# A change to a kernel

A Trainium2 kernel in Tile for eight cores. Each change is traced through the code before it is run; then its result is given, and at the end why.

## The inputs

From the reference program:

~~~python
D_MODEL = 2048
BATCH = 1
SEQ = 256
DEPTH = 2
CTX_LEN = 256
GRID_W = 64
Q_BLOCK = 128
ROPE_THETA = 10000.0
EPS = 1e-6
GQA_HEADS = 8
GQA_KV_HEADS = 2
GQA_GROUP = GQA_HEADS // GQA_KV_HEADS
GQA_HEAD_DIM = 128
GQA_WIDTH = GQA_HEADS * GQA_HEAD_DIM
MLA_HEADS = 8
MLA_NOPE_DIM = 128
MLA_ROPE_DIM = 64
MLA_QK_DIM = MLA_NOPE_DIM + MLA_ROPE_DIM
MLA_V_DIM = 128
MLA_Q_RANK = 512
MLA_KV_RANK = 512
MLA_WIDTH = MLA_HEADS * MLA_V_DIM
D_MIX = GQA_WIDTH + MLA_WIDTH
IN_SIZES = (GQA_WIDTH, GQA_KV_HEADS * GQA_HEAD_DIM, GQA_KV_HEADS * GQA_HEAD_DIM, GQA_WIDTH,
            MLA_Q_RANK, MLA_KV_RANK, MLA_ROPE_DIM, MLA_WIDTH)
D_IN = GQA_WIDTH + 2 * GQA_KV_HEADS * GQA_HEAD_DIM + GQA_WIDTH + MLA_Q_RANK + MLA_KV_RANK + MLA_ROPE_DIM + MLA_WIDTH
kernel_name = "hybrid_gqa_mla_prefix_dit"
_drawn_inputs = setup_float32
def setup_float32(seed: int = 0) -> dict:
    key = jax.random.key(0)
    ks = jax.random.split(key, 16)
    f = jnp.float32
    nrm = lambda k, shape, s: jax.random.normal(k, shape, f) * s
    return {
        "x": nrm(ks[0], (BATCH, SEQ, D_MODEL), 1.0),
        "c": nrm(ks[1], (BATCH, D_MODEL), 1.0),
        "ctx": nrm(ks[2], (BATCH, CTX_LEN, D_MODEL), 1.0),
        "c_ctx": nrm(ks[3], (D_MODEL,), 1.0),
        "w_ada": nrm(ks[4], (DEPTH, D_MODEL, 3 * D_MODEL), 0.5 * D_MODEL ** -0.5),
        "b_ada": nrm(ks[5], (DEPTH, 3 * D_MODEL), 0.01),
        "norm_g": 1.0 + nrm(ks[6], (DEPTH, D_MODEL), 0.02),
        "w_in": nrm(ks[7], (DEPTH, D_MODEL, D_IN), D_MODEL ** -0.5),
        "q_gain": 1.0 + nrm(ks[8], (DEPTH, GQA_HEAD_DIM), 0.02),
        "k_gain": 1.0 + nrm(ks[9], (DEPTH, GQA_HEAD_DIM), 0.02),
        "cq_gain": 1.0 + nrm(ks[10], (DEPTH, MLA_Q_RANK), 0.02),
        "ckv_gain": 1.0 + nrm(ks[11], (DEPTH, MLA_KV_RANK), 0.02),
        "w_uq": nrm(ks[12], (DEPTH, MLA_Q_RANK, MLA_HEADS * MLA_QK_DIM), MLA_Q_RANK ** -0.5),
        "w_ukv": nrm(ks[13], (DEPTH, MLA_KV_RANK, MLA_HEADS * (MLA_NOPE_DIM + MLA_V_DIM)), MLA_KV_RANK ** -0.5),
        "w_out": nrm(ks[14], (DEPTH, D_MIX, D_MODEL), D_MIX ** -0.5),
        "final_g": 1.0 + nrm(ks[15], (D_MODEL,), 0.02),
    }
def setup_float32(seed=0):
    import zlib
    import numpy as np
    out = dict(_drawn_inputs(seed))
    spreads = {}
    factors = {'ctx': 3.851,
     'b_ada': 8.0,
     'norm_g': 8.0,
     'q_gain': 8.0,
     'k_gain': 8.0,
     'cq_gain': 8.0,
     'ckv_gain': 8.0,
     'w_uq': 3.664,
     'final_g': 2.746}
    for name, (base, spread) in spreads.items():
        noise = np.random.default_rng([zlib.crc32(name.encode()), seed]).standard_normal(out[name].shape)
        drawn = base * np.exp(spread * noise) if base else spread * noise
        out[name] = __import__('jax').numpy.asarray(drawn.astype(out[name].dtype))
    for name, factor in factors.items():
        out[name] = (out[name] * factor).astype(out[name].dtype)
    return out
def setup_inputs():
    return {k: jnp.asarray(v).astype(jnp.bfloat16) for k, v in setup_float32(0).items()}
~~~

## The kernel

This version passes the check below. Parts that the changes do not touch are left out, as marked.

~~~python
from contextlib import ExitStack
import numpy as np
import concourse.bass as bass
from concourse import mybir
F32 = mybir.dt.float32
F32R = mybir.dt.float32r
F16 = mybir.dt.float16
BF16 = mybir.dt.bfloat16
AF = mybir.ActivationFunctionType
ALU = mybir.AluOpType
AX = mybir.AxisListType
D = 2048
EPS = 1e-6
KT = D // 128
GRID_W = 64
OFF_Q, OFF_KV, OFF_G, OFF_C, OFF_KR, OFF_M = 0, 1024, 1536, 2560, 3584, 3648
def input_shard_spec():
    return {}
def _rope_tables(rot_dim, n=256):
    rows = n // GRID_W
    row = np.repeat(np.arange(rows, dtype=np.float64), GRID_W)
    col = np.tile(np.arange(GRID_W, dtype=np.float64), rows)
    nf = rot_dim // 4
    inv = 10000.0 ** (-np.arange(nf, dtype=np.float64) / nf)
    ang = np.concatenate([row[:, None] * inv[None], col[:, None] * inv[None]], axis=-1)
    cos, sin = np.cos(ang).T, np.sin(ang).T
    return (
        np.concatenate([cos, cos], 0).astype(np.float32),
        np.concatenate([-sin, sin], 0).astype(np.float32),
    )
def _swap(n):
    m = np.zeros((n, n), np.float32)
    h = n // 2
    for i in range(n):
        m[i, (i + h) % n] = 1.0
    return m
def kernel(tc, ins, outs):
    nc = tc.nc
    out = outs[0]
    V, S, PE, G = nc.vector, nc.scalar, nc.tensor, nc.gpsimd
    pid = nc.partition_id()
    half = pid // 4
    with ExitStack() as es:
# ... lines 44 to 46 left out
        wk = es.enter_context(tc.sbuf_pool(name="wk", bufs=1))
# ... lines 48 to 50 left out
        pat = es.enter_context(tc.psum_pool(name="pat", bufs=2))
        pbs = es.enter_context(tc.psum_pool(name="pbs", bufs=1))
        def mmp(shape, name="mm"):
            return pmm.tile(shape, F32, name=name, tag="mm")
        def ssp(shape, name="ss"):
            return pss.tile(shape, F32, name=name, tag="ss")
        def atp(shape, name="at"):
            return pat.tile(shape, F32, name=name, tag="at")
        ada_all = [big.tile([128, 8, 8], F32, name=f"ada_all{l}") for l in range(2)]
        c_all = big.tile([128, 8, 2, 512], F16, name="c_all")
        cs_all = big.tile([8, 512], F32R, name="cs_all")
        kv_all = big.tile([128, 8, 2, 320], F16, name="kv_all")
        y_all = [[big.tile([128, 8, 256], F16, name=f"y_all{j}{hd}") for hd in range(2)] for j in range(2)]
        h_full = big.tile([128, 2, 16, 256], F16, name="h_full")
        x_all = [h_full[:, j, :, :].rearrange("p (r b) f -> p r (b f)", b=2) for j in range(2)]
        xs_all = [big.tile([8, 256], F32R, name=f"xs_all{j}") for j in range(2)]
        f_all = [y_all[0][t][:] for t in range(2)]
        fs_all = [big.tile([128, 8, 1], F32, name=f"fs_all{t}") for t in range(2)]
# ... lines 69 to 73 left out
        def send(pairs):
            sem = next(sems)
            tot = 0
            for dst, src, pat_ in pairs:
                tot += cc.remote_dma_broadcast_einops(dst, src, remote_sem=sem, repeat=pat_)
            cc.wait_inc(sem, tot, acquire=[d for d, _, _ in pairs])
        ET = mybir.EngineType
        ms = tc.manual_schedule(engines={ET.PE, ET.Activation, ET.DVE})
        ms.__enter__()
        c_sb = const.tile([128, 2, 16], BF16, name="c_sb")
# ... lines 84 to 96 left out
        def compact(tab):
            t3 = tab.reshape(tab.shape[0], GRID_W and 4, GRID_W)
            h = tab.shape[0] // 2
            nf = h // 2
            r, c = np.ones((tab.shape[0], 4), np.float32), np.ones((tab.shape[0], GRID_W), np.float32)
            for o in (0, h):
                r[o:o + nf] = t3[o:o + nf, :, 0]
                c[o + nf:o + h] = t3[o + nf:o + h, 0, :]
            return np.concatenate([r, c], 1)
        def packed(parts, name, eng):
# ... lines 107 to 112 left out
            t = const.tile(list(arr.shape), F32, name=name)
# ... lines 114 to 119 left out
        row1 = const.tile([20, 128], BF16, name="row1")
        row2 = const.tile([9, 256], BF16, name="row2")
        x_t = [big.tile([128, D], BF16, name=f"x_t{t}", tag=f"x_t{t}") for t in range(4)]
        def load_x(t):
            src = ins["ctx"][0, t * 128:(t + 1) * 128, :] if t < 2 else ins["x"][0, (t - 2) * 128:(t - 1) * 128, :]
            nc.sync.dma_start(out=x_t[t][:], in_=src)
# ... lines 126 to 136 left out
        def gate(t):
            if gates["src"] is not None:
                (S.copy if gates.get("act") else G.tensor_copy)(t[0:1, 0, 0:1], gates["src"])
            return t
        def load_ada(l, which, ws):
            wa = ins["w_ada"][l, :, :].rearrange("(p k) (s c) -> p k s c", k=16, s=3)
            for s in which:
                if s == 2:
                    ws[s] = []
                    for hh in range(2):
                        t = gate(big.tile([128, 8, 256], BF16, name=f"wgate{l}{hh}", tag=f"x_t{2 + hh}"))
# ... lines 148 to 150 left out
                t = gate(wpool.tile([128, 16, 256], BF16, name=f"wada{s}_{l}", tag=f"wada{s}"))
# ... lines 152 to 154 left out
        def load_win(l, names, d):
# ... lines 156 to 164 left out
            for nm in names:
                off, n = shapes[nm]
                t = gate(wpool.tile([128, 16, n], BF16, name=f"w{nm}{l}", tag=f"w{nm}"))
# ... lines 168 to 170 left out
        def load_mla(l):
            a = gate(wpool.tile([128, 4, 192], BF16, name=f"wuq{l}", tag="wuq"))
            nc.sync.dma_start(out=a[:], in_=ins["w_uq"][l, :, :].rearrange("(k p) n -> p k n", p=128)[:, :, bass.ds(pid * 192, 192)])
            b = gate(wpool.tile([128, 4, 256], BF16, name=f"wukv{l}", tag="wukv"))
            nc.sync.dma_start(out=b[:], in_=ins["w_ukv"][l, :, :].rearrange("(k p) n -> p k n", p=128)[:, :, bass.ds(pid * 256, 256)])
            return a, b
        def load_wout(l):
            ts = []
            for hd in range(2):
                t = gate(big.tile([128, 8, 256], BF16, name=f"wout{l}{hd}", tag=f"x_t{hd}"))
                nc.sync.dma_start(out=t[:], in_=ins["w_out"][l, hd * 1024:(hd + 1) * 1024, :].rearrange("(k p) n -> p k n", p=128)[:, :, bass.ds(pid * 256, 256)])
                ts.append(t)
            return ts
        wada0 = load_ada(0, (1,), {})
        load_ada(0, (0,), wada0)
        ident = const.tile([128, 128], BF16, name="ident")
        V.tensor_copy(ident[:], identf)
        ident16 = const.tile([128, 128], F16, name="ident16")
        V.tensor_copy(ident16[:], identf)
        onesb = const.tile([128, 128], BF16, name="onesb")
        V.memset(onesb[:], 1.0)
        onesf = const.tile([128, 128], F32, name="onesf")
        V.memset(onesf[:], 1.0)
        onesr = const.tile([128, 128], F32R, name="onesr")
        V.tensor_copy(onesr[:], onesf[:])
        onesD = const.tile([8, 128], F32R, name="onesD")
        V.tensor_scalar(onesD[:], onesf[0:8, :], 1.0 / D, None, op0=ALU.mult)
        sel = const.tile([8, 2, 128], F32R, name="selr")
        G.tensor_copy(sel[:], sel_[0:8, :].rearrange("p (s o) -> p s o", o=1).to_broadcast([8, 2, 128]))
        swap = const.tile([128, 128], F32, name="swap")
        swap64t = const.tile([64, 64], F32, name="swap64")
        for h_ in range(2):
            G.tensor_copy(swap[:, h_ * 64:(h_ + 1) * 64], identf[:, (1 - h_) * 64:(2 - h_) * 64])
            G.tensor_copy(swap64t[:, h_ * 32:(h_ + 1) * 32], identf[0:64, (1 - h_) * 32:(2 - h_) * 32])
        swap128, swap64 = swap[:], swap64t[:]
        tabs_ = []
        for i_, n_ in enumerate((128, 128, 64, 64)):
            t = const.tile([n_, 256], F32, name=f"tab{i_}")
# ... lines 209 to 214 left out
        epst = const.tile([128, 1], F32, name="epst")
# ... lines 216 to 219 left out
        sil = const.tile([128, 3, 32], F32, name="sil")
# ... lines 221 to 225 left out
        sce = const.tile([128, 16, 2, 2], F16, name="sce")
# ... lines 227 to 229 left out
        col2 = const.tile([128, 2, 9], F32, name="col2")
        def col2_mm():
            colp = atp([128, 64], "colp")
            for b in range(2):
                PE.matmul(colp[:, b * 9:(b + 1) * 9], row2[:, b * 128:(b + 1) * 128], ident[0:9, 0:9], start=True, stop=True)
            V.tensor_copy(col2[:], colp[:, 0:18].rearrange("p (b n) -> p b n", b=2))
            V.tensor_scalar(col2[:, :, 1:6:3], col2[:, :, 1:6:3], 1.0, None, op0=ALU.add)
        sce_t = {"t": sce}
        gbc = const.tile([128, 2, 256], F32, name="gbc")
        def bcast(i, col):
            gbp = atp([128, 256], "gbp")
            for b in range(2):
                dgg = wk.tile([128, 128], F32R, name="dgg", tag="f1kr", bufs=2)
                V.tensor_scalar(dgg[:], identf, col(b), None, op0=ALU.mult)
                PE.matmul(gbp[:, b * 128:(b + 1) * 128], onesr[:], dgg[:], start=True, stop=True)
            V.tensor_copy(gbc[:, i, :], gbp[:])
        def ada_part(s, ws):
            return ada_part2(ada_part1(s, ws, atp([128, 2, 4], "adap")))
        def ada_part1(s, ws, ps):
            for b in range(2):
                for k in range(16):
                    w_ = ws[s][:, k, :] if s < 2 else ws[s][k // 8][:, k % 8, :]
                    PE.matmul(ps[:, b, :], w_[:, b * 128:(b + 1) * 128], sce_t["t"][:, k, :, :].rearrange("p h j -> p (h j)"), start=(k == 0), stop=(k == 15))
            return ps
        def ada_part2(ps):
            sb = sm.tile([128, 2, 4], F32, name="adas", tag="adas")
            V.tensor_copy(sb[:], ps[:])
            return sb
        s_own = [None, None]
        def ada_sc(l, ws, pss_=None):
            msg = msg0 if l == 0 else const.tile([128, 2, 2, 2], F32, name=f"ada_msg{l}")
            for s, o in ((0, 1), (1, 0)):
                p = ada_part(s, ws) if pss_ is None else pss_[s]
                for b in range(2):
                    V.scalar_tensor_tensor(msg[:, b, o, :], p[:, b, 0:2], col2[:, b, l * 3 + s:l * 3 + s + 1], p[:, b, 2:4], op0=ALU.add, op1=ALU.add)
                    if s == 1:
                        V.tensor_scalar(msg[:, b, o, :], msg[:, b, o, :], col2[:, b, 6 + l:7 + l], None, op0=ALU.mult)
            s_own[l] = msg
            send([(ada_all[l][:], msg[:].rearrange("p b s j -> p (b s j)"), "R p f -> S p R f")])
        def ada_gate(l, ps):
            t = const.tile([128, 2, 2], F32, name=f"gate{l}")
            p = ada_part2(ps)
            for b in range(2):
                V.scalar_tensor_tensor(t[:, b, :], p[:, b, 0:2], col2[:, b, l * 3 + 2:l * 3 + 3], p[:, b, 2:4], op0=ALU.add, op1=ALU.add)
            return t
        msg0 = const.tile([128, 2, 2, 2], F32, name="ada_msg0")
        s_own[0] = msg0
        gates["src"] = None
        xo = big.tile([128, 4, 256], BF16, name="xo")
        def aview(l):
            return ada_all[l][:].rearrange("p r (b s j) -> p (r b) s j", b=2, s=2)
        def shift_cols(l, late=None):
            t = const.tile([128, 16, 2, 2], F16, name=f"shf{l}")
            if late is not None:
                S.copy(t[0:1, 0, 0, 0:1], late)
            a = aview(l)[:, :, 1, :]
            S.copy(t[:, :, 0, :], a)
            V.tensor_tensor(t[:, :, 1, :], a, t[:, :, 0, :], op=ALU.subtract)
            return t
        def rstd_into(r, ps, scale=1.0, pw=-0.5):
            S.activation(r, ps, AF.Ln, scale=scale, bias=epst[:])
            S.activation(r, r, AF.Exp, scale=pw)
        rbc = big.tile([128, 2, 256], F32, name="rbc")
        rflat = rbc[:].rearrange("p j f -> p (j f)")
        xlo = big.tile([128, 2, 16, 256], BF16, name="xlo", tag="xlo")
        h16 = xlo[:].bitcast(F16)
        def xt(t, eng):
            j, tt = t // 2, t % 2
            for k4 in range(4):
                ps = (mmp if k4 % 2 else ssp)([128, 4, 128], "xtp")
                for kk in range(4):
                    k = k4 * 4 + kk
                    PE.matmul(ps[:, kk, :], x_t[t][:, k * 128:(k + 1) * 128], ident[:], start=True, stop=True)
                dst = xlo[:, j, k4 * 4:k4 * 4 + 4, tt * 128:(tt + 1) * 128]
                (S.copy if eng[k4] == "S" else V.tensor_copy)(dst, ps[:])
        ssq = const.tile([128, 4], F32, name="ssq")
        ssqs = [ssq[:, t:t + 1] for t in range(4)]
        def rows_stat(t):
            junk = y_all[t // 2][t % 2][:].rearrange("p k f -> p (k f)")
            S.activation(junk, x_t[t][:], AF.Square, accum_out=ssqs[t])
# ... lines 310 to 322 left out
        krt = const.tile([64, 2, 64], F32, name="krt")
# ... lines 324 to 328 left out
        asp = const.tile([128, 4, 16, 2], F32, name="asp")
# ... lines 330 to 333 left out
        def hk(E, k):
            for s_, dst in ((2, lambda k: h_full[:, :, k, :]), (3, hlo)):
                for j in range(2):
                    o, i, c_ = dst(k)[:, j, :], xlo[:, j, k, :], asp[:, s_, k, j:j + 1]
                    if E is S:
                        S.activation(o, i, AF.Copy, scale=c_)
                    else:
                        E.tensor_scalar(o, i, c_, None, op0=ALU.mult)
        hls = {}
        def hlo(k):
            i = k // 4
            if i not in hls:
                hls[i] = big.tile([128, 2, 4, 256], F16, name=f"hl{i}", tag=f"x_t{i}")
            return hls[i][:, :, k % 4, :]
        def h16k(E, k):
            for j in range(2):
                o, i, c_ = h16[:, j, k, :], xlo[:, j, k, :], a0[:, k, 0, j:j + 1]
                if E is S:
                    S.activation(o, i, AF.Copy, scale=c_)
                else:
                    E.tensor_scalar(o, i, c_, None, op0=ALU.mult)
        def rstd_dg(ts):
            for t in ts:
                dg = wk.tile([128, 128], F32, name="dg", tag="f1k", bufs=4)
                V.tensor_scalar(dg[:], identf, ssqs[t], None, op0=ALU.mult)
                dgs[t] = dg
        def rstd_mm(ts):
            if "rp" not in hold:
                hold["rp"] = atp([128, 512], "rxp")
            for t in ts:
                PE.matmul(hold["rp"][:, t * 128:(t + 1) * 128], onesf[:], dgs[t][:], start=True, stop=True)
        dgs = {}
        hold = {}
        flag = const.tile([128, 3], F32, name="flag")
        G.tensor_copy(flag[:], flag_.rearrange("p (r f) -> p r f", f=3)[:, bass.ds(pid, 1), :].squeeze(1))
        kg = const.tile([128, 2], F32, name="kg")
        cose = const.tile([128, 256], F32, name="cose")
        G.tensor_scalar(cose[:], cos128, 1.0, flag[:, 2:3], op0=ALU.subtract, op1=ALU.mult)
        col1 = const.tile([128, 24], F32, name="col1")
        def col1_mm():
            colq = atp([128, 24], "colq")
            PE.matmul(colq[:, 0:20], row1[:], ident[0:20, 0:20], start=True, stop=True)
            V.tensor_copy(col1[:, 0:20], colq[:, 0:20])
            PE.matmul(colq[:, 20:24], swap128, col1[:, 0:4], start=True, stop=True)
            V.tensor_copy(col1[:, 20:24], colq[:, 20:24])
            V.tensor_scalar(kg[:], col1[:, 2:4], 1.0, flag[:, 1:2], op0=ALU.subtract, op1=ALU.mult)
            V.tensor_scalar(kg[:], kg[:], 1.0, None, op0=ALU.add)
        def make_tabs(l):
            qt = const.tile([128, 2, 256], F32, name=f"qtab{l}", tag="qtab")
            kt = const.tile([128, 2, 256], F32, name=f"ktab{l}", tag="ktab")
            cg = const.tile([128, 1], F32, name=f"cgain{l}")
            V.tensor_copy(cg[:], col1[:, bass.ds(pid + half * 4 + (4 + 4 * l), 1)])
            E = G if l == 0 else V
            E.tensor_scalar(kt[:, 0, :], cose[:], 1.0, kg[:, l:l + 1], op0=ALU.add, op1=ALU.mult)
            E.tensor_scalar(kt[:, 1, :], sin128, flag[:, 2:3], col1[:, 22 + l:23 + l], op0=ALU.mult, op1=ALU.mult)
            E.tensor_scalar(qt[:, 0, :], cos128, col1[:, l:l + 1], None, op0=ALU.mult)
            E.tensor_scalar(qt[:, 1, :], sin128, col1[:, 20 + l:21 + l], None, op0=ALU.mult)
            return qt, kt, cg
        swr = const.tile([128, 128], F32R, name="swr")
        G.tensor_copy(swr[:], swap128)
        kvm = const.tile([128, 2, 320], F16, name="kvm")
        G.memset(kvm[64:128, :, 256:320], 0.0)
        def biases(bsum, win, shf, pb, names):
            ids = []
            for nm in names:
                i = ("c", "kv", "kr", "q", "g", "m").index(nm)
                ids.append(i)
                m = 64 if nm == "kr" else 128
                for k in range(KT):
                    PE.matmul(pb[:m, i, :], win[nm][:, k, :m], shf[:, k, :, :].rearrange("p h j -> p (h j)"), start=(k == 0), stop=(k == KT - 1))
            for m, lo_, hi_ in ((128, 0, 2), (64, 2, 3), (128, 3, 6)):
                g_ = [i for i in ids if lo_ <= i < hi_]
                if not g_:
                    continue
                lo_, hi_ = g_[0], g_[-1] + 1
                braw = sm.tile([128, 6, 4], F32, name="braw", tag="braw", bufs=2)
                V.tensor_copy(braw[:m, lo_:hi_, :], pb[:m, lo_:hi_, :])
                V.tensor_tensor(bsum[:m, lo_:hi_, :], braw[:m, lo_:hi_, 0:2], braw[:m, lo_:hi_, 2:4], op=ALU.add)
        win1 = {}
        bsum0 = const.tile([128, 6, 2], F32, name="bsum0")
        bsum1 = const.tile([128, 6, 2], F32, name="bsum1")
        xT = big.tile([128, 2, 512], F32, name="xT")
        xn = big.tile([128, 2, 256], F32, name="xn")
        def jv(ap):
            return ap.rearrange("p (j f) -> p j f", f=256)
# ... lines 419 to 422 left out
        class Layer:
            def __init__(L, l, win, bsum, tabs):
                L.l, L.win, L.bsum = l, win, bsum
                L.qtab, L.ktab, L.cgain = tabs
                L.lo = 0 if l == 0 else 256
                L.nq = 512 - L.lo
                L.hl = l == 0
                L.nhl = 2 if L.hl else 1
                L.tok_q = lambda h, k: h[:, l:2, k, :]
                L.cm = wk.tile([128, 2, 512], F16, name="cm", tag="cm")
                L.gs = {}
                L.PT = {}
                L.ym = [[wk.tile([128, 256], F16, name=f"ym{j}{hd}", tag=f"ym{j}{hd}") for hd in range(2)] for j in range(2)]
            def buf(L, i):
                if L.hl:
                    return h_full[:].bitcast(F32).rearrange("p j k f -> p (j k f)")[:, i * 512:(i + 1) * 512]
                if "scr" not in hold:
                    hold["scr"] = big.tile([128, 8, 512], F32, name="scr", tag="xlo")
                return hold["scr"][:, i, :]
            def gemm(L, ps, nm, tok, src, ks=range(KT), first=True, last=True):
                m = 64 if nm == "kr" else 128
                for k in ks:
                    PE.matmul(ps, L.win[nm][:, k, :m], tok(src, k), start=(first and k == 0), stop=(last and k == KT - 1))
            def gate_mm(L, nm, ks):
                if nm not in L.gs:
                    L.gs[nm] = (mmp if nm == "m" else ssp)([128, 512], "gp")
                L.gemm(jv(L.gs[nm][:, :L.nq]), nm, L.tok_q, h16 if L.hl else h_full, ks)
            def gate_pre(L, nm, b0):
                V.tensor_tensor(L.buf(b0)[:, L.lo:], L.gs[nm][:, :L.nq], rflat[:, L.lo:], op=ALU.mult)
            def gate_neg(L, nm="gm"):
                if "nb" not in L.__dict__:
                    L.nb = sm.tile([128, 2, 2], F32, name="gnb", tag="gnb", bufs=1)
                for n_ in nm:
                    i = "gm".index(n_)
                    V.tensor_scalar(L.nb[:, i, :], L.bsum[:, 4 + i, :], -1.0, None, op0=ALU.mult)
            def gate_act1(L, nm, b0, b1):
                gu, ge = L.buf(b0), L.buf(b1)
                for j in range(L.l, 2):
                    js = slice(j * 256, (j + 1) * 256)
                    S.activation(ge[:, js], gu[:, js], AF.Exp, scale=-1.0, bias=L.nb[:, "gm".index(nm), j:j + 1])
            def gate_act2(L, nm, b0, b1):
                ge = L.buf(b1)
                S.activation(ge[:, L.lo:], ge[:, L.lo:], AF.Ln, bias=onesf[:, 0:1])
                S.activation(ge[:, L.lo:], ge[:, L.lo:], AF.Exp, scale=-1.0)
            def gate_fin(L, nm, b0, b1):
                t = wk.tile([128, 512], F16, name="gs" + nm, tag="gs" + nm)
                for j in range(L.l, 2):
                    js = slice(j * 256, (j + 1) * 256)
                    V.scalar_tensor_tensor(t[:, js], L.buf(b0)[:, js], L.bsum[:, 4 + "gm".index(nm), j:j + 1], L.buf(b1)[:, js], op0=ALU.add, op1=ALU.mult)
                L.gs[nm] = t
            def c_pre(L):
                L.U = wk.tile([128, 512], F32, name="U", tag="f2k", bufs=4)
                L.csq = wk.tile([128, 512], F32R, name="csq", tag="f2k", bufs=4)
                L.bcg = sm.tile([128, 2], F32, name="bcg", tag="bcg", bufs=1)
                V.tensor_scalar(L.bcg[:], L.bsum[:, 0, :], L.cgain[:], None, op0=ALU.mult)
            def c_evacj(L, j):
                js = slice(j * 256, (j + 1) * 256)
                V.tensor_tensor(L.U[:, js], L.cp[:, js], rflat[:, js], op=ALU.mult)
                S.activation(L.cm[:, 0, js], L.U[:, js], AF.Identity, scale=L.cgain[:], bias=L.bcg[:, j:j + 1])
                L.c_sq((j,))
            def c_sq(L, jj=(0, 1)):
                for j in jj:
                    js = slice(j * 256, (j + 1) * 256)
                    S.activation(L.csq[:, js], L.U[:, js], AF.Square, bias=L.bsum[:, 0, j:j + 1])
            def c_lo(L):
                for j in range(2):
                    js = slice(j * 256, (j + 1) * 256)
                    lo_ = wk.tile([128, 256], F32, name="clo", tag="f1k", bufs=4)
                    V.tensor_scalar(lo_[:], L.U[:, js], L.cgain[:], L.bcg[:, j:j + 1], op0=ALU.mult, op1=ALU.add)
                    V.tensor_tensor(L.cm[:, 1, js], lo_[:], L.cm[:, 0, js], op=ALU.subtract)
            def c_evac1(L):
                L.c_pre()
                V.tensor_tensor(L.U[:], L.cp[:], rflat, op=ALU.mult)
                for j in range(2):
                    js = slice(j * 256, (j + 1) * 256)
                    S.activation(L.cm[:, 0, js], L.U[:, js], AF.Identity, scale=L.cgain[:], bias=L.bcg[:, j:j + 1])
                L.c_sq()
                L.c_lo()
            def c_send(L):
                csp = atp([128, 512], "csp") if L.hl else pbs.tile([128, 512], F32, name="csp", tag="pb")
                PE.matmul(csp[0:1, :], onesr[:, 0:1], L.csq[:], start=True, stop=True)
                csr = wk.tile([1, 512], F32R, name="csr", tag="f2k", bufs=4)
                S.copy(csr[:], csp[0:1, :])
                send([
                    (c_all[:, :, 0:L.nhl, :], L.cm[:, 0:L.nhl, :], "R p h f -> S p R h f"),
                    (cs_all[:], csr[:], "R p f -> S (R p) f"),
                ])
            def kv_evac1(L):
                ku = L.ku = wk.tile([128, 256], F32 if L.hl else F32R, name="ku", tag="f1k" if L.hl else "f1kr", bufs=4 if L.hl else 2)
                V.tensor_tensor(ku[:], L.kvp[:], rbc[:, bass.ds(half, 1), :].squeeze(1), op=ALU.mult)
                V.tensor_scalar(ku[:], ku[:], L.bsum[:, 1, bass.ds(half, 1)], None, op0=ALU.add)
                L.ksq = wk.tile([128, 256], F32R, name="ksq", tag="f1kr", bufs=2)
                S.activation(L.ksq[:], ku[:], AF.Square)
                kru = L.kru = wk.tile([128, 64], F32, name="kru", tag="kru")
                V.tensor_tensor(kru[:64, :], L.krp[:64, :], rflat[:64, bass.ds(pid * 64, 64)], op=ALU.mult)
                V.tensor_scalar(kru[:64, :], kru[:64, :], L.bsum[:64, 2, bass.ds(half, 1)], None, op0=ALU.add)
            def kv_mid(L):
                L.kst = atp([128, 256], "kst")
                PE.matmul(L.kst[:], onesr[:], L.ksq[:], start=True, stop=True)
                L.krot = atp([128, 320], "krot")
                PE.matmul(L.krot[:, 0:256], swap128 if L.hl else swr[:], L.ku[:], start=True, stop=True)
                PE.matmul(L.krot[:64, 256:320], swap64, L.kru[:64, :], start=True, stop=True)
            def kv_evac2(L):
                ku, kru = L.ku, L.kru
                krs = wk.tile([128, 256], F32, name="krs", tag="f1k", bufs=4)
                rstd_into(krs[:], L.kst[:], scale=1.0 / 128, pw=flag[:, 0:1])
                V.tensor_tensor(ku[:], ku[:], L.ktab[:, 0, :], op=ALU.mult)
                kt2 = wk.tile([128, 256], F32, name="kt2", tag="f1k", bufs=4)
                V.tensor_tensor(kt2[:], L.krot[:, 0:256], L.ktab[:, 1, :], op=ALU.mult)
                V.tensor_tensor(ku[:], ku[:], kt2[:], op=ALU.add)
                krt2 = wk.tile([128, 64], F32, name="krt2", tag="krt2")
                V.tensor_tensor(kru[:64, :], kru[:64, :], krt[:, 0, :], op=ALU.mult)
                V.tensor_tensor(krt2[:64, :], L.krot[:64, 256:320], krt[:, 1, :], op=ALU.mult)
                if L.hl:
                    V.tensor_tensor(ku[:], ku[:], krs[:], op=ALU.mult)
                    S.copy(kvm[:, 0, 0:256], ku[:])
                    V.tensor_tensor(kru[:64, :], kru[:64, :], krt2[:64, :], op=ALU.add)
                    S.copy(kvm[:64, 0, 256:320], kru[:64, :])
                    V.tensor_tensor(kvm[:, 1, 0:256], ku[:], kvm[:, 0, 0:256], op=ALU.subtract)
                    V.tensor_tensor(kvm[:64, 1, 256:320], kru[:64, :], kvm[:64, 0, 256:320], op=ALU.subtract)
                else:
                    V.tensor_tensor(kvm[:64, 0, 256:320], kru[:64, :], krt2[:64, :], op=ALU.add)
                    V.tensor_tensor(kvm[:, 0, 0:256], ku[:], krs[:], op=ALU.mult)
                send([(kv_all[:, :, 0:L.nhl, :], kvm[:, 0:L.nhl, :], "R p h f -> S p R h f")])
            def q_evac1(L):
                lo = L.lo
                L.qu = L.buf(0)
                qu = L.qu
                V.tensor_tensor(qu[:, lo:], L.qp[:, :L.nq], rflat[:, lo:], op=ALU.mult)
                for j in range(L.l, 2):
                    V.tensor_scalar(qu[:, j * 256:(j + 1) * 256], qu[:, j * 256:(j + 1) * 256], L.bsum[:, 3, j:j + 1], None, op0=ALU.add)
                L.qsq = wk.tile([128, 512], F32R, name="qsq", tag="f2k", bufs=4)
                S.activation(L.qsq[:, lo:], qu[:, lo:], AF.Square)
                L.qT = wk.tile([128, 2, 512], F16, name="qT", tag="qT")
                if L.hl:
                    S.activation(L.qT[:, 0, 0:256], qu[:, 0:256], AF.Copy, scale=col1[:, 0:1])
                    V.scalar_tensor_tensor(L.qT[:, 1, 0:256], qu[:, 0:256], col1[:, 0:1], L.qT[:, 0, 0:256], op0=ALU.mult, op1=ALU.subtract)
            def q_mid(L):
                L.stp = atp([128, 4, 2], "stp")
                for t in range(L.lo // 128, 4):
                    PE.matmul(L.stp[:, t, :], L.qsq[:, t * 128:(t + 1) * 128], onesr[:, 0:2], start=True, stop=True)
                L.qrot = atp([128, 256], "rot")
                PE.matmul(L.qrot[:], swap128, L.qu[:, 256:512], start=True, stop=True)
            def q_evac2(L):
                t0 = L.lo // 128
                L.sq = sm.tile([128, 4, 1], F32, name="sq", tag="sq", bufs=1)
                S.activation(L.sq[:, t0:, :], L.stp[:, t0:, 0:1], AF.Ln, scale=1.0 / 128, bias=epst[:])
                S.activation(L.sq[:, t0:, :], L.sq[:, t0:, :], AF.Exp, scale=-0.5)
                L.rope(L.qT[:, :, 256:512], L.qu[:, 256:512], L.qrot[:], 128, L.qtab[:, 0, :], L.qtab[:, 1, :])
                V.tensor_scalar(L.sq[:, t0:, :], L.sq[:, t0:, :], 128 ** -0.5, None, op0=ALU.mult)
            def rope(L, dst, src, rp, n, cosT, sinT):
                t2 = wk.tile([128, 256], F32, name="rt2", tag="f1k", bufs=4)
                V.tensor_tensor(src, src, cosT, op=ALU.mult)
                V.tensor_tensor(t2[:n, :], rp, sinT, op=ALU.mult)
                if L.hl:
                    V.tensor_tensor(t2[:n, :], src, t2[:n, :], op=ALU.add)
                    S.copy(dst[:, 0, :], t2[:n, :])
                    V.tensor_tensor(dst[:, 1, :], t2[:n, :], dst[:, 0, :], op=ALU.subtract)
                else:
                    V.tensor_tensor(dst[:, 0, :], src, t2[:n, :], op=ALU.add)
            def stats(L):
                rkp = atp([128, 512], "rkp")
                PE.matmul(rkp[:], sel[:, 1, :], cs_all[:], start=True, stop=True)
                L.rckv = L.buf(1)
                rstd_into(L.rckv, rkp[:])
            def stats2(L):
                stc = atp([128, 4, 2], "stc")
                for t in range(4):
                    PE.matmul(stc[:, t, :], cs_all[:, t * 128:(t + 1) * 128], sel[:, :, 0], start=True, stop=True)
                L.scq = sm.tile([128, 4, 2], F32, name="scq", tag="scq", bufs=1)
                rstd_into(L.scq[:], stc[:])
                L.sqm = sm.tile([128, 4, 1], F32, name="sqm", tag="sqm", bufs=1)
                V.tensor_scalar(L.sqm[:], L.scq[:, :, 0:1], 192 ** -0.5, None, op0=ALU.mult)
            def v_copy(L):
                L.vraw = wk.tile([128, 2, 256], F16, name="vraw", tag="vraw")
                V.tensor_copy(L.vraw[:], kvv[:, bass.ds(half + 2, 1), :, 0, 0:256].squeeze(1))
            def v_mm(L):
                vflat = L.vraw[:].rearrange("p a f -> p (a f)")
                vp = atp([128, 4, 128], "vp")
                for t in range(4):
                    PE.matmul(vp[:, t, :], vflat[:, t * 128:(t + 1) * 128], ident16[:], start=True, stop=True)
                L.vg = wk.tile([128, 4, 128], F16, name="vg", tag="vg")
                S.copy(L.vg[:], vp[:])
            def up(L, ps, w, c0, n0, part=(0, 1)):
                its = [(h, kk) for h in range(L.nhl) for kk in range(4)]
                n = len(its)
                for i in range(n * part[0] // 2, n * (part[1] + 1) // 2):
                    h, kk = its[i]
                    PE.matmul(ps, w(kk), c_all[:, c0 + kk, h, n0:512], start=(i == 0), stop=(i == n - 1))
            def kn_mm(L):
                L.knp = mmp([128, 512], "knp")
                L.up(L.knp[:], lambda kk: L.wukv[:, kk, 0:128], 4, 0)
            def kn_evac(L):
                L.kn = wk.tile([128, 2, 512], F16, name="kn", tag="kn")
                if L.hl:
                    L.knf = L.buf(2)
                    V.tensor_tensor(L.knf, L.knp[:], L.rckv, op=ALU.mult)
                    S.copy(L.kn[:, 0, :], L.knf)
                else:
                    V.tensor_tensor(L.kn[:, 0, :], L.knp[:], L.rckv, op=ALU.mult)
            def kn_lo(L):
                G.tensor_tensor(L.kn[:, 1, :], L.knf, L.kn[:, 0, :], op=ALU.subtract)
            def qr_mm(L):
                L.qrp = pbs.tile([128, 512], F32, name="qrp", tag="pb")
                L.up(L.qrp[:64, :L.nq], lambda kk: L.wuq[:, kk, 128:192], 0, L.lo)
            def qr_evac(L):
                L.qr0 = L.buf(3)
                L.qr = wk.tile([64, 2, 512], F16, name="qr", tag="qr")
                S.copy(L.qr0[:64, L.lo:], L.qrp[:64, :L.nq])
            def qn_mm(L, part):
                if part[0] == 0:
                    L.qnp = mmp([128, 512], "qnp")
                L.up(L.qnp[:, :L.nq], lambda kk: L.wuq[:, kk, 0:128], 0, L.lo, part)
            def qn_evac(L):
                L.qn = wk.tile([128, 2, 512], F16, name="qn", tag="cm")
                S.copy(L.qn[:, 0, L.lo:], L.qnp[:, :L.nq])
                if L.hl:
                    V.tensor_tensor(L.qn[:, 1, L.lo:], L.qnp[:, :L.nq], L.qn[:, 0, L.lo:], op=ALU.subtract)
            def qr_mid(L):
                L.rrot = mmp([128, 256], "rot")
                PE.matmul(L.rrot[:64, :], swap64, L.qr0[:64, 256:512], start=True, stop=True)
            def qr_rope(L):
                if L.hl:
                    S.copy(L.qr[:, 0, 0:256], L.qr0[:64, 0:256])
                    V.tensor_tensor(L.qr[:, 1, 0:256], L.qr0[:64, 0:256], L.qr[:, 0, 0:256], op=ALU.subtract)
                L.rope(L.qr[:, :, 256:512], L.qr0[:64, 256:512], L.rrot[:64, :], 64, cos64, sin64)
            def vm_mm(L):
                L.vmp = pbs.tile([128, 4, 128], F32, name="vmp", tag="pb")
                for t in range(4):
                    for kk in range(4):
                        PE.matmul(L.vmp[:, t, :], c_all[:, 4 + kk, 0, t * 128:(t + 1) * 128], L.wukv[:, kk, 128:256], start=(kk == 0), stop=(kk == 3))
            def vm_evac(L):
                L.vm = wk.tile([128, 4, 128], F16, name="vm", tag="vm")
                V.tensor_tensor(L.vm[:], L.vmp[:], L.scq[:, :, 1:2].to_broadcast([128, 4, 128]), op=ALU.mult)
        class Unit:
            def __init__(u, L, hd, j, tt):
                u.L, u.hd, u.j, u.t, u.tt = L, hd, j, j * 2 + tt, tt
                u.nkv = 256 if j == 0 else 512
                u.nb = u.nkv // 128
            def score(u):
                L = u.L
                u.sp = ssp([128, 2, 256], "sp")
                sp, na, ts_ = u.sp, u.nb // 2, slice(u.t * 128, (u.t + 1) * 128)
                items = []
                for a, b in ((0, 0), (1, 0), (0, 1)) if L.hl else ((0, 0),):
                    if u.hd == 0:
                        items.append((sp[:, :na, :], L.qT[:, a, ts_], kvv[:, bass.ds(half, 1), 0:na, b, 0:256].squeeze(1)))
                    else:
                        items.append((sp[:, :na, :].rearrange("p a f -> p (a f)"), L.qn[:, a, ts_], L.kn[:, b, :256 * na]))
                        items.append((sp[:, :na, :].rearrange("p a (r f) -> p (a r) f", f=64), L.qr[:, a, ts_], kv_all[:64, 0:4 * na, b, 256:320]))
                for i, (o, w, m) in enumerate(items):
                    PE.matmul(o, w, m, start=(i == 0), stop=(i == len(items) - 1))
            def soft(u):
                L = u.L
                sp = u.sp[:].rearrange("p a f -> p (a f)")[:, :u.nkv]
                sc = L.sq[:, u.t, :] if u.hd == 0 else L.sqm[:, u.t, :]
                nm = sm.tile([128, 1], F32, name="nm", tag="nm")
                V.tensor_reduce(nm[:], sp, axis=AX.X, op=ALU.max, negate=True)
                nbias = sm.tile([128, 1], F32, name="nbias", tag="nbias")
                V.tensor_tensor(nbias[:], nm[:], sc, op=ALU.mult)
                u.P = wk.tile([128, 512], F16, name="P", tag="P", bufs=3)
                u.sume = sm.tile([128, 1], F32, name="sume", tag="sume")
                S.activation(u.P[:, :u.nkv], sp, AF.Exp, scale=sc, bias=nbias[:], accum_out=u.sume[:])
            def norm(u):
                ri = sm.tile([128, 1], F32, name="ri", tag="ri")
                V.reciprocal(ri[:], u.sume[:])
                u.dgp = wk.tile([128, 128], F16, name="dgp", tag="dgp", bufs=2)
                V.tensor_scalar(u.dgp[:], ident16[:], ri[:], None, op0=ALU.mult)
            def trans(u):
                u.ptp = atp([128, 4, 128], "ptp")
                for b in range(u.nb):
                    PE.matmul(u.ptp[:, b, :], u.P[:, b * 128:(b + 1) * 128], u.dgp[:], start=True, stop=True)
            def pcopy(u, E=None):
                key = (u.hd, u.j)
                if u.tt == 0:
                    u.L.PT[key] = wk.tile([128, 4, 256], F16, name="PT", tag="PT", bufs=2)
                dst = u.L.PT[key][:, :u.nb, u.tt * 128:(u.tt + 1) * 128]
                (V.tensor_copy if (u.tt == 0 or E is V) else S.copy)(dst, u.ptp[:, :u.nb, :])
            def pcopy2(u):
                dst = u.L.PT[(u.hd, u.j)]
                h_ = u.nb // 2
                ts_ = slice(u.tt * 128, (u.tt + 1) * 128)
                V.tensor_copy(dst[:, :h_, ts_], u.ptp[:, :h_, :])
                S.copy(dst[:, h_:u.nb, ts_], u.ptp[:, h_:u.nb, :])
            def av(u):
                L = u.L
                PT, vv = L.PT[(u.hd, u.j)], L.vg if u.hd == 0 else L.vm
                u.opx = atp([128, 512], "op")
                u.op = u.opx[:, 0:256]
                for b in range(u.nb):
                    PE.matmul(u.op, vv[:, b, :], PT[:, b, :], start=(b == 0), stop=(b == u.nb - 1))
            def out(u):
                y = u.L.ym[u.j][u.hd]
                V.tensor_tensor(y[:], u.op, u.L.gs["gm"[u.hd]][:, u.j * 256:(u.j + 1) * 256], op=ALU.mult)
                send([(y_all[u.j][u.hd][:], y[:], "R p f -> S p R f")])
        def xop(bs):
            for b in bs:
                ps = ssp([128, 512], "xop")
                for t in range(4):
                    PE.matmul(ps[:, t * 128:(t + 1) * 128], xo[:, t, b * 128:(b + 1) * 128], ident[:], start=True, stop=True)
                S.copy(xT[:, b, :], ps[:])
        ops = {}
        def outp(hd, j, b):
            if hd == 0:
                ops[j, b] = (mmp if j == 0 else ssp)([128, 256], "wop")
            ps = ops[j, b]
            for r in range(8):
                PE.matmul(ps[:], hold["wout0"][hd][:, r, b * 128:(b + 1) * 128], y_all[j][hd][:, r, :], start=(hd == 0 and r == 0), stop=(hd == 1 and r == 7))
        def loads_mla0():
            gates["src"] = L.cm[0:1, 1, 511:512]
            L.wuq, L.wukv = load_mla(0)
            gates["src"] = None
        def loads0():
            gates["src"] = kvm[0:1, 1, 256:257]
            load_win(0, ("m",), win0)
            gates["src"] = None
            nc.sync.dma_start(out=xo[:, 0:2, :], in_=ins["ctx"][0, :, :].rearrange("(t p) d -> p t d", p=128)[:, :, bass.ds(pid * 256, 256)])
            nc.sync.dma_start(out=xo[:, 2:4, :], in_=ins["x"][0, :, :].rearrange("(t p) d -> p t d", p=128)[:, :, bass.ds(pid * 256, 256)])
            load_ada(0, (2,), wada0)
            hold["wout0"] = load_wout(0)
            load_win(1, ("c", "kv", "kr", "q"), win1)
        def loads_a(src):
            gates["src"] = src
            hold["mla1"] = load_mla(1)
            load_win(1, ("g",), win1)
            gates["src"] = None
        def loads2():
            gates["src"] = kvm[0:1, 0, 0:1]
            load_ada(1, (2,), wada1)
            hold["wout1"] = load_wout(1)
            gates["src"] = None
# ... lines 754 to 757 left out
        shf0 = const.tile([128, 16, 2, 2], F16, name="shf0")
# ... lines 759 to 768 left out
        def gk(ps, nm, tok, ks):
            m = 64 if nm == "kr" else 128
            for k in ks:
                for src in (h_full[:, :, k, :], hlo(k)):
                    n_ = cnt.get(nm, 0)
                    cnt[nm] = n_ + 1
                    PE.matmul(ps, win0[nm][:, k, :m], tok(src), start=(n_ == 0), stop=(n_ == 31))
        def gc(*ks):
            gk(jv(cp[:]), "c", lambda h: h, ks)
        def gq(*ks):
            gk(jv(qp[:]), "q", lambda h: h, ks)
        cnt = {}
        pb = pbs.tile([128, 6, 4], F32, name="pb", tag="pb")
# ... lines 782 to 814 left out
        L = Layer(0, win0, bsum0, tabs0)
        L.cp, L.qp = cp, qp
        L.kvp = mmp([128, 256], "kvp")
        L.krp = ssp([128, 64], "krp")
# ... lines 819 to 841 left out
        L.gate_neg("g")
        L.q_mid()
        L.gate_mm("g", range(10, 16))
        L.q_evac2()
        L.gate_pre("g", 4)
        U = [Unit(L, hd, j, tt) for hd in range(2) for j in range(2) for tt in range(2)]
# ... lines 848 to 850 left out
        U[0].soft()
        L.kn_mm()
        U[1].soft()
        L.v_mm()
# ... lines 855 to 862 left out
        biases(bsum0, win0, shf0, pb, ("m",))
        L.kn_evac()
        U[3].score()
        L.qr_mm()
        U[2].norm()
        U[3].soft()
        U[2].trans()
        L.qr_evac()
        L.qn_mm((0, 1))
        U[2].pcopy()
        U[3].norm()
# ... lines 874 to 876 left out
        L.qn_evac()
        L.qr_mid()
        U[3].pcopy()
        L.qr_rope()
# ... lines 881 to 896 left out
        U[5].score()
        L.gate_act2("m", 6, 7)
        U[5].soft()
        U[6].score()
        U[4].norm()
        U[4].trans()
        L.gate_fin("m", 6, 7)
        U[6].soft()
        U[4].pcopy()
        U[7].score()
        U[5].norm()
        U[5].trans()
        U[5].pcopy()
        U[6].norm()
        U[7].soft()
        U[6].trans()
        U[5].av()
        U[6].pcopy()
        U[5].out()
        outp(0, 0, 0)
        U[7].norm()
        U[7].trans()
        outp(0, 0, 1)
        U[7].pcopy2()
        U[7].av()
        U[7].out()
        gates["src"], gates["act"] = L.ym[1][1][0:1, 0:1], True
        load_win(1, ("m",), win1)
        gates["src"] = gates["act"] = None
        xop((0,))
        outp(0, 1, 0)
        apb = pbs.tile([128, 6, 4], F32, name="apb", tag="pb")
        ada_part1(1, wada1, apb[:, 0:2, :])
        outp(0, 1, 1)
        xop((1,))
        ada_part1(0, wada1, apb[:, 2:4, :])
        adas1 = const.tile([128, 6, 4], F32, name="adas1")
        V.tensor_copy(adas1[:, 0:4, :], apb[:, 0:4, :])
        ada_sc(1, wada1, [adas1[:, 2:4, :], adas1[:, 0:2, :]])
        xm = [wk.tile([128, 2, 256], F16, name="xm", tag=("vraw", "vg")[j]) for j in range(2)]
        xq = {}
        def xo1(j, b, done=False):
            xs_ = xT[:, b, j * 256:(j + 1) * 256]
            if not done:
                outp(1, j, b)
            V.scalar_tensor_tensor(xs_, ops[j, b][:], hold["gate0"][:, b, j:j + 1], xs_, op0=ALU.mult, op1=ALU.add)
            xq[j, b] = wk.tile([128, 256], BF16, name="xq", tag="xq", bufs=3)
            S.activation(xq[j, b][:], xs_, AF.Square)
            V.tensor_scalar(xm[j][:, b, :], xs_, s_own[1][:, b, 0, j:j + 1], None, op0=ALU.mult)
        def xsend(j):
            xsp = atp([128, 256], "xsp")
            for b in range(2):
                PE.matmul(xsp[0:1, :], onesb[:, 0:1], xq[j, b][:], start=(b == 0), stop=(b == 1))
            xr = wk.tile([1, 256], F32R, name="xr", tag="f1kr", bufs=2)
            V.tensor_copy(xr[:], xsp[0:1, :])
            send([
                (x_all[j], xm[j][:].rearrange("p b f -> p (b f)"), "R p f -> S p R f"),
                (xs_all[j][:], xr[:], "R p f -> S (R p) f"),
            ])
        outp(1, 0, 0)
        hold["gate0"] = ada_gate(0, ada_part1(2, wada0, atp([128, 2, 4], "adap")))
        xo1(0, 0, True)
        xo1(0, 1)
        shf1 = shift_cols(1)
        xo1(1, 0)
        xsend(0)
        xo1(1, 1)
        pb = pbs.tile([128, 6, 4], F32, name="pb", tag="pb")
        biases(bsum1, win1, shf1, pb, ("c",))
        xsend(1)
        biases(bsum1, win1, shf1, pb, ("kv", "kr"))
        def xnt():
            for tt in range(2):
                ps = mmp([128, 2, 128], "xnp")
                for b in range(2):
                    PE.transpose(ps[:, b, :], xT[:, b, 256 + tt * 128:256 + (tt + 1) * 128], identf)
                V.tensor_copy(xn[:, tt, :], ps[:].rearrange("p b f -> p (b f)"))
        L = Layer(1, win1, bsum1, make_tabs(1))
        L.wuq, L.wukv = hold["mla1"]
        def rx(j):
            rp = atp([128, 256], "rxp")
            PE.matmul(rp[:], onesD[:], xs_all[j][:], start=True, stop=True)
            rstd_into(rbc[:, j, :], rp[:])
        L.cp = mmp([128, 512], "cp")
        L.kvp = mmp([128, 256], "kvp")
        L.krp = ssp([128, 64], "krp")
        L.c_pre()
        rx(0)
        L.gemm(L.cp[:, 0:256], "c", lambda h, k: h[:, 0, k, :], h_full)
        rx(1)
        L.c_evacj(0)
        L.gemm(L.cp[:, 256:512], "c", lambda h, k: h[:, 1, k, :], h_full)
        biases(bsum1, win1, shf1, pb, ("q",))
        L.c_evacj(1)
        L.gemm(L.kvp[:], "kv", tok_kv, h_full)
        L.gemm(L.krp[:64, :], "kr", tok_kr, h_full)
        L.c_send()
        L.kv_evac1()
        L.qp = ssp([128, 512], "qp")
        L.gemm(jv(L.qp[:, :256]), "q", L.tok_q, h_full, ks=range(0, 6))
        L.kv_mid()
        L.gemm(jv(L.qp[:, :256]), "q", L.tok_q, h_full, ks=range(6, 16))
        L.kv_evac2()
        loads2()
        L.q_evac1()
        pb2 = pbs.tile([128, 6, 4], F32, name="pb2", tag="pb")
        biases(bsum1, win1, shf1, pb2, ("g", "m"))
        L.stats()
        L.stats2()
        L.q_mid()
        L.q_evac2()
        L.kn_mm()
        L.qr_mm()
        L.qn_mm((0, 1))
        L.kn_evac()
        L.qr_evac()
        xnt()
        A = [Unit(L, 0, 1, tt) for tt in range(2)]
        M = [Unit(L, 1, 1, tt) for tt in range(2)]
        A[0].score()
        A[1].score()
        L.qr_mid()
        L.v_copy()
        A[0].soft()
        L.v_mm()
        A[1].soft()
        L.gate_mm("g", range(16))
        L.gate_neg()
        A[0].norm()
        L.qn_evac()
        A[0].trans()
        L.qr_rope()
        A[1].norm()
        A[1].trans()
        A[0].pcopy()
        A[1].pcopy()
        L.gate_pre("g", 4)
        M[0].score()
        L.gate_act1("g", 4, 5)
        A[1].av()
        L.gate_mm("m", range(0, 8))
        M[0].soft()
        M[1].score()
        L.gate_act2("g", 4, 5)
        L.vm_mm()
        L.gate_mm("m", range(8, 16))
        M[1].soft()
        L.gate_fin("g", 4, 5)
        A[1].out()
        M[0].norm()
        M[0].trans()
        L.gate_pre("m", 6)
        M[1].norm()
        L.vm_evac()
        M[1].trans()
        g1ps = ada_part1(2, wada1, pbs.tile([128, 2, 4], F32, name="adap", tag="pb"))
        M[0].pcopy()
        L.gate_act1("m", 6, 7)
        M[1].pcopy()
        L.gate_act2("m", 6, 7)
        L.gate_fin("m", 6, 7)
        M[1].av()
        M[1].out()
        gate1 = ada_gate(1, g1ps)
        wout1 = hold["wout1"]
        fps = {}
        def fout(hd, tt):
            if hd == 0:
                fps[tt] = ssp([128, 256], "fop")
            ps = fps[tt]
            for r in range(8):
                PE.matmul(ps[:], y_all[1][hd][:, r, tt * 128:(tt + 1) * 128], wout1[hd][:, r, :], start=(hd == 0 and r == 0), stop=(hd == 1 and r == 7))
            if hd == 0:
                return
            tmp = wk.tile([128, 256], F32, name="ftmp", tag="f1k", bufs=4)
            V.tensor_tensor(tmp[:], ps[:], gbc[:, 0, :], op=ALU.mult)
            V.tensor_tensor(xn[:, tt, :], tmp[:], xn[:, tt, :], op=ALU.add)
        fout(0, 0)
        bcast(0, lambda b: gate1[:, b, 1:2])
        fout(0, 1)
        for tt in range(2):
            fout(1, tt)
            tmp = xn[:, tt, :]
            fst = sm.tile([128, 1], F32, name="fst", tag="fst")
            fj = wk.tile([128, 256], BF16, name="fj", tag="xq", bufs=3)
            S.activation(fj[:], tmp, AF.Square, accum_out=fst[:])
            fm = wk.tile([128, 256], F16, name="fm", tag=("vraw", "vg")[tt])
            V.tensor_tensor(fm[:], tmp, gbc[:, 1, :], op=ALU.mult)
            send([
                (f_all[tt], fm[:], "R p f -> S p R f"),
                (fs_all[tt][:], fst[:], "R p f -> S p R f"),
            ])
        for tt in range(2):
            fs = sm.tile([128, 1], F32, name="fsum", tag="fsum")
            V.tensor_reduce(fs[:], fs_all[tt][:].rearrange("p r o -> p (r o)"), axis=AX.X, op=ALU.add)
            rstd_into(fs[:], fs[:], scale=1.0 / D)
            ot = big.tile([128, D], BF16, name="ot", tag=f"x_t{tt}")
            ov = ot[:].rearrange("p (r f) -> p r f", r=8)
            V.tensor_scalar(ov[:, 0:6, :], f_all[tt][:, 0:6, :], fs[:], None, op0=ALU.mult)
            S.activation(ov[:, 6:8, :], f_all[tt][:, 6:8, :], AF.Copy, scale=fs[:])
            nc.sync.dma_start(out=out[0, tt * 128:(tt + 1) * 128, :], in_=ot[:])
        ms.__exit__(None, None, None)
~~~

## The check

Each version is built for the chip and then run in the instruction-level simulator with its race detector on. The run must end, and the outputs must be finite and agree with the reference within bounds. A version can fail by a data race, a semaphore race, a deadlock, NaN or inf, wrong values, a read of memory that it has not written, or a refusal by the build. The simulator fills memory that was never written with NaN and refuses most reads of bytes that still belong to an earlier tile. Tile gives a tile its slot at its first write; tiles of one tag take their slots in the order in which the code first writes them, while other ready work may be reordered; a deadlock over slots is found when the kernel is built.

## Change 1, to the kernel above

~~~diff
--- before.py
+++ after.py
@@ -546,7 +546,7 @@
                 send([(kv_all[:, :, 0:L.nhl, :], kvm[:, 0:L.nhl, :], "R p h f -> S p R h f")])
             def q_evac1(L):
                 lo = L.lo
-                L.qu = L.buf(0)
+                L.qu = L.buf(0) if L.hl else wk.tile([128, 512], F32R, name="qu", tag="f2k", bufs=4)[:]
                 qu = L.qu
                 V.tensor_tensor(qu[:, lo:], L.qp[:, :L.nq], rflat[:, lo:], op=ALU.mult)
                 for j in range(L.l, 2):
@@ -558,11 +558,16 @@
                     S.activation(L.qT[:, 0, 0:256], qu[:, 0:256], AF.Copy, scale=col1[:, 0:1])
                     V.scalar_tensor_tensor(L.qT[:, 1, 0:256], qu[:, 0:256], col1[:, 0:1], L.qT[:, 0, 0:256], op0=ALU.mult, op1=ALU.subtract)
             def q_mid(L):
+                def rot():
+                    L.qrot = atp([128, 256], "rot")
+                    PE.matmul(L.qrot[:], swap128 if L.hl else swr[:], L.qu[:, 256:512], start=True, stop=True)
+                if not L.hl:
+                    rot()
                 L.stp = atp([128, 4, 2], "stp")
                 for t in range(L.lo // 128, 4):
                     PE.matmul(L.stp[:, t, :], L.qsq[:, t * 128:(t + 1) * 128], onesr[:, 0:2], start=True, stop=True)
-                L.qrot = atp([128, 256], "rot")
-                PE.matmul(L.qrot[:], swap128, L.qu[:, 256:512], start=True, stop=True)
+                if L.hl:
+                    rot()
             def q_evac2(L):
                 t0 = L.lo // 128
                 L.sq = sm.tile([128, 4, 1], F32, name="sq", tag="sq", bufs=1)
@@ -1002,24 +1007,24 @@
         pb2 = pbs.tile([128, 6, 4], F32, name="pb2", tag="pb")
         biases(bsum1, win1, shf1, pb2, ("g", "m"))
         L.stats()
+        L.q_mid()
         L.stats2()
-        L.q_mid()
+        xnt()
         L.q_evac2()
-        L.kn_mm()
-        L.qr_mm()
-        L.qn_mm((0, 1))
-        L.kn_evac()
-        L.qr_evac()
-        xnt()
         A = [Unit(L, 0, 1, tt) for tt in range(2)]
         M = [Unit(L, 1, 1, tt) for tt in range(2)]
         A[0].score()
         A[1].score()
-        L.qr_mid()
         L.v_copy()
         A[0].soft()
         L.v_mm()
         A[1].soft()
+        L.kn_mm()
+        L.qr_mm()
+        L.kn_evac()
+        L.qr_evac()
+        L.qn_mm((0, 1))
+        L.qr_mid()
         L.gate_mm("g", range(16))
         L.gate_neg()
         A[0].norm()
~~~

### Trace

1. Hunks in order.
- `q_evac1`: in layer 1 `L.qu` becomes a `[128, 512]` F32R tile of tag `f2k` (`bufs=4`) instead of `scr` slice 0.
- `q_mid`: in layer 1 `qrot` (tag `at`) is made before `stp` (tag `at`), with `swr` as its weights. Layer 0 keeps its order.
- Driver: `L.q_mid()` moves ahead of `L.stats2()`, and `xnt()` moves ahead of `L.q_evac2()`. The group `kn_mm`, `qr_mm`, `kn_evac`, `qr_evac`, `qn_mm`, `qr_mid` moves behind `A[1].soft()`, with `qn_mm` now after the evacuations. PSUM tags touched: `at`, `mm`, `pb`.

2. Does the new `qu` fit in `f2k`? The tag's order in layer 1 is U, csq, csr, qu, qsq. The fifth tile, qsq, needs U's slot. U's last layer 1 readers are the Identity and Square in `c_evacj(1)`, emitted before `c_send`, and `c_lo` is not called in layer 1. No later `f2k` tile appears in the printed code, so the slots suffice.

3. Who writes qu before it is read? `V.tensor_tensor(qu[:, lo:], ...)` with lo=256 writes columns 256:512. The Square, the rotation matmul and `rope` all read 256:512 only. Columns 0:256 are read only under `L.hl`. The bytes are covered.

4. Is the matmul legal? `swr` is F32R, filled by `G.tensor_copy(swr[:], swap128)`, and qu is F32R, so the operands match. The output is 256 fp32, or 1 KiB, inside one 2 KiB bank. It is a single start/stop matmul, and its weights form a permutation. `rope` then multiplies qu in place, and Tile orders that write behind the matmul's read.

5. `scr` is now first written by `stats` through `L.buf(1)`, since `hold["scr"]` is created on demand. Slice 0 has no other layer 1 user: the gates use 4 to 7, `qr0` uses 3 and `rckv` uses 1. Nothing reads an unwritten slice.

6. Now the `at` slots. `pat` has `bufs=2`, and `atp` gives every tile the tag `at`. The new layer 1 order is kst, krot, rkp, qrot, stp, stc. Before the change it was kst, krot, rkp, stc, stp, qrot.
- kst and krot are released by `kv_evac2`.
- rkp takes slot 0 and is released by the Ln in `rstd_into(L.rckv, rkp[:])`.
- qrot takes slot 1. Its only reader is `V.tensor_tensor(t2[:n, :], rp, sinT, ...)` in `rope`, inside `q_evac2`.
- stp takes slot 0 after rkp. Its only reader is `S.activation(L.sq[:, t0:, :], L.stp[:, t0:, 0:1], AF.Ln, ...)`, also in `q_evac2`.
- stc is first written by the matmuls of `stats2`, and both slots are held.

7. Can `q_evac2` run first and free a slot? The block is under `tc.manual_schedule(engines={ET.PE, ET.Activation, ET.DVE})`, which puts all three engines concerned in the written order. The driver writes `q_mid`, `stats2`, `xnt`, `q_evac2`.
- ACT: `rstd_into(L.scq[:], stc[:])` stands ahead of the Ln that reads stp.
- DVE: `V.tensor_scalar(L.sqm[:], L.scq[:, :, 0:1], ...)` stands ahead of the rope that reads qrot.
- PE: stc's matmuls wait for a slot.

So stc waits for stp or qrot to be released. The stp release sits behind an ACT instruction that needs stc, and the qrot release sits behind a DVE instruction that needs `scq`, which needs stc. Both exits are closed.

8. Could stc share a bank or find a third slot? PSUM tiles are padded to one bank each and the tag has two slots, so no. In the old order, stp followed stc once rkp was drained, and qrot needed stc's slot, which the Ln of `stats2` released earlier on ACT. The cycle arises from the move.

9. Remaining places. `xnt` takes two `mm` tiles, each drained by a V copy. knp is drained by `kn_evac` before `qn_mm`, and rrot can use knp's slot while qnp waits for `qn_evac`. qrp (`pb`) is drained by `qr_evac` before `vm_mm`. `A` units have `hd` 0, so `score` needs qT and `kv_all` but not kn or qr. `M[0].score()` still follows `qn_evac` and `qr_rope`. No second fault shows.

10. Forecast: the three-tile demand on the two `at` slots is met on every schedule that keeps the written ACT and DVE orders, and comes before any value could matter. The cycle should be reported when the kernel is built. The one doubt is whether the manual schedule lets `q_evac2`'s ready readers pass `stats2`.

Verdict before the run: it deadlocks (chance of passing: 5 in 100).

### Result

The version deadlocked.

~~~text
concourse.bass_interp.DeadlockException: Deadlock detected!
Tile stc_1816 (needed by I-1817, InstMatmult from kernel.py::596) is waiting for a slot of tag 'at' of pool 'pat' (bufs=2); all of that tag's slots are held by rot_1811, stp_1813.
If the tiles on a line above must be live at the same time, raise bufs= for their tag or give some of them another tag.
Core 0, ins I-1818, InstMatmult from kernel.py::596 deadlocked waiting for instruction I-1817, InstMatmult from kernel.py::596 to start in instruction I-1818
Core 0, ins I-1819, InstMatmult from kernel.py::596 deadlocked waiting for instruction I-1817, InstMatmult from kernel.py::596 to start in instruction I-1819
Core 0, ins I-1822, InstActivation from kernel.py::290 deadlocked waiting for instruction I-1818, InstMatmult from kernel.py::596 to complete in instruction I-1822
Core 0, ins I-1822, InstActivation from kernel.py::290 deadlocked waiting for instruction I-1819, InstMatmult from kernel.py::596 to complete in instruction I-1822
Core 0, ins I-1822, InstActivation from kernel.py::290 deadlocked waiting for instruction I-1817, InstMatmult 
~~~

## Trying a fix

Steps 6 and 7 found this: `stc_1816`, first written by I-1817, finds both `at` slots held by `rot_1811` and `stp_1813`; activation I-1822 waits for its matmuls. The message is cut there. The readers in `q_evac2` must come before `stats2`, which keeps the rotation early.

~~~diff
--- before.py
+++ after.py
@@ -1009,7 +1009,7 @@
         L.stats()
         L.q_mid()
-        L.stats2()
         xnt()
         L.q_evac2()
+        L.stats2()
         A = [Unit(L, 0, 1, tt) for tt in range(2)]
         M = [Unit(L, 1, 1, tt) for tt in range(2)]
~~~

`q_evac2` reads `stp` on ACT and `qrot` on DVE without needing `scq`, so both slots come free before `stc`; `vp` then follows with at most two live. `scq` and `sqm` are still written before `vm_evac` and `M[0].soft()`. What remains is the F32R rounding of `qu` under sharp softmax scores, and the pool sizes in left-out lines for the moved `mm` tiles. Both look modest, since `ku` already takes the same rounding. Chance of passing: 88 in 100.

The patched version passed the check.

The run confirms that the order `q_mid`, `xnt`, `q_evac2`, `stats2` builds and passes the check, which also bears out the values with `qu` in F32R; it was not run on a chip. The patch cures the fault. It gives up the place of `stats2` ahead of `xnt` and `q_evac2`. The other hunks passed only together, so none is proven alone.

## Why change 1 failed

When a tile waits for a slot, at least one of the tiles that hold the slots must have last accesses that do not depend on the waiting tile: neither they nor, under a manual schedule that lists their engines, anything ahead of them on those engines may need it. Here both holders, `qrot` and `stp`, fail this. This comes from `bufs=2`, from `tc.manual_schedule` over PE, Activation and DVE, read as keeping the written order, and from the deadlock report. Before the change, `stats2` stood ahead of `q_mid`, so its own Ln drained `stc`.

On a chip. The build stops while the instructions are being ordered, so no program exists and nothing reaches a chip.

The trace in hindsight. Steps 6 and 7 decided it, and both hold. The open doubt of step 10, whether the manual schedule lets ready readers in `q_evac2` pass `stats2`, is settled: they did not. Step 9's claim that rrot can use knp's slot rests on the slot count of tag `mm`, whose pool line is left out; the patched version keeps that order and was built, so no deadlock over slots came of it. The trace named no second fault, and the run of the patched version showed none.

To carry over. When a block that allocates tiles is moved ahead of another on the same tag under a manual schedule, count the live tiles against `bufs`. Where the slots are all held, check that at least one holder's last readers stand, on their own engines, before anything that needs the next tile.
